# A change to a kernel

A Trainium2 kernel in Tile. Each change is traced through the code before it is run; then its result is given, and at the end why.

## The inputs

From the reference program:

~~~python
D_MODEL = 1024
BATCH = 1
SEQ = 256
DEPTH = 2
HEAD_DIM = 128
N_Q_HEADS = 8
N_KV_HEADS = 2
Q_PER_KV = N_Q_HEADS // N_KV_HEADS
ATTN_WIDTH = N_Q_HEADS * HEAD_DIM
KV_WIDTH = N_KV_HEADS * HEAD_DIM
WINDOW = 128
BLOCK = 128
ROPE_THETA = 10000.0
D_RNN = D_MODEL
N_RNN_BLOCKS = 8
RNN_BLOCK_W = D_RNN // N_RNN_BLOCKS
CONV_W = 4
LRU_C = 8.0
N_IN = ATTN_WIDTH + 2 * KV_WIDTH + 2 * D_RNN + 2 * D_MODEL
SPLITS = [ATTN_WIDTH,
          ATTN_WIDTH + KV_WIDTH,
          ATTN_WIDTH + 2 * KV_WIDTH,
          ATTN_WIDTH + 2 * KV_WIDTH + D_RNN,
          ATTN_WIDTH + 2 * KV_WIDTH + 2 * D_RNN,
          ATTN_WIDTH + 2 * KV_WIDTH + 2 * D_RNN + D_MODEL]
N_GROUPS = 4
EXPERTS_PER_GROUP = 8
N_EXPERTS = N_GROUPS * EXPERTS_PER_GROUP
TOP_K = 2
D_EXPERT = 512
MOE_BLOCK = 128
ALPHA = (2 * DEPTH) ** 0.25
BETA = (8 * DEPTH) ** -0.25
LN_EPS = 1e-5
kernel_name = "hybrid_gqa_rglru_hmoe_encoder"
~~~

The reference program's inputs, by name, type and shape:

~~~text
x: float32 [1, 256, 1024]
w_in: float32 [2, 1024, 5632]
w_sink: float32 [2, 8]
w_conv: float32 [2, 4, 1024]
b_conv: float32 [2, 1024]
w_rec_gate: float32 [2, 2, 8, 128, 128]
b_rec_gate: float32 [2, 2, 1024]
w_in_gate: float32 [2, 2, 8, 128, 128]
b_in_gate: float32 [2, 2, 1024]
lru_lambda: float32 [2, 2, 1024]
w_attn_o: float32 [2, 1024, 1024]
w_rnn_o: float32 [2, 1024, 1024]
w_out: float32 [2, 1024, 1024]
ln_g: float32 [2, 2, 1024]
ln_b: float32 [2, 2, 1024]
w_router_group: float32 [2, 1024, 4]
b_router_group: float32 [2, 4]
w_router_expert: float32 [2, 1024, 32]
b_router_expert: float32 [2, 32]
w_exp_gate: float32 [2, 32, 1024, 512]
w_exp_up: float32 [2, 32, 1024, 512]
w_exp_down: float32 [2, 32, 512, 1024]
~~~

## The kernel

This version passes the check below.

~~~python
import math
from contextlib import ExitStack
import numpy as np
import concourse.bass as bass
import concourse.tile as tile
from concourse import mybir
from concourse._compat import with_exitstack
F32 = mybir.dt.float32
F32R = mybir.dt.float32r
BF16 = mybir.dt.bfloat16
I32 = mybir.dt.int32
AF = mybir.ActivationFunctionType
OP = mybir.AluOpType
AX = mybir.AxisListType
ET = mybir.EngineType
PSUM = bass.MemoryType.PSUM
P = 128
DEPTH = 2
D = 1024
T = 256
KC = D // P
HD = 128
NH = 8
NKV = 2
NE = 32
NG = 4
NR = 64
EPG = 8
FE = 512
FC = FE // P
CAP = 32
ALPHA = (2 * DEPTH) ** 0.25
LN_EPS = 1e-5
LRU_C = 8.0
SCALE = HD ** -0.5
NEG = -1e30
ITEMS = (["k", "v", "q0", "q1", "xr0", "yr0", "q2", "q3", "xr1", "yr1", "xr2", "yr2", "xr3", "yr3"]
         + [f"g{w}{j}" for j in range(4) for w in "ar"] + [f"ao{j}" for j in range(4)]
         + ["rn0", "rn1", "out0", "rn2", "out1", "rn3", "out2", "out3"])
NI = len(ITEMS)
POS = {n: i for i, n in enumerate(ITEMS)}
IW = 2048
NSLOT = 5
GW = 1024
AW = 12288
PIECE = 4096
NHL = 3
SCRATCH = 1024
PIPE = 8
NW5 = 3
NW7 = 16
NW8 = 4
NW9 = (0, 8, 0)
NW1 = 4
NW2 = (0, 0)
NW3 = 3
NW14 = 2
NW10 = 2
NW11 = 2
NW12 = 2
NW13 = 2
NW4 = 4
HI_DVE = range(8, 48, 2)
C_ID, C_COS, C_SIN, C_IOTA, C_D32, C_D4, C_AID, C_FOLD, C_BIT = 0, 128, 384, 640, 768, 800, 804, 932, 968
NC32 = 1000
HALF = NE // 2
B_ID, B_MASK, B_U, B_ONE = 0, 128, 640, 768
NCBF = 769
S_CONV, S_CB, S_BR, S_BI, S_LAM = 0, 32, 40, 56, 72
NSM = 88
class Lane:
    def __init__(self):
        self.now = 0.0
        self.live = []
    def add(self, gen, delay=0.0):
        self.live.append([self.now + delay, gen])
    def run(self, gen_due=None):
        progress = True
        while progress:
            progress = False
            for it in sorted(self.live, key=lambda t: t[0]):
                if it[0] <= self.now:
                    try:
                        it[0] = self.now + next(it[1])
                    except StopIteration:
                        self.live.remove(it)
                    progress = True
    def flush(self, gen=None):
        while any(gen is None or it[1] is gen for it in self.live):
            self.now = max(self.now, min(it[0] for it in self.live))
            self.run()
@with_exitstack
def trunk(ctx: ExitStack, tc: tile.TileContext, x_in, mixw, gatew, small, sink, lngb, rw, rb, wg, wu, wd,
          c32, cbf, out):
    nc = tc.nc
    pe, ve, sc, gp, sp = nc.tensor, nc.vector, nc.scalar, nc.gpsimd, nc.sync
    const = ctx.enter_context(tc.tile_pool(name="const", bufs=1, side="left"))
    arena = ctx.enter_context(tc.tile_pool(name="arena", bufs=1, side="left", reuse_waits="tile"))
    x = const.tile([P, 2, D], F32, name="x")
    C = const.tile([P, NC32], F32, name="C")
    B = const.tile([P, NCBF], BF16, name="B")
    A = arena.tile([P, AW], F32, name="A")
    E = arena.tile([P, PIECE], F32, name="E")
    warm = const.tile([P, 4], F32, name="warm")
    ve.memset(warm, 1.0)
    sc.activation(warm[:, 1:2], warm[:, 0:1], AF.Tanh)
    epst = const.tile([P, 1], F32, name="epst")
    ve.memset(epst, LN_EPS)
    sp.dma_start(C[:, 0:C_COS], c32[:, 0:C_COS])
    for h in range(2):
        sp.dma_start(x[:, h, :], x_in[h * P:(h + 1) * P, :])
    ident = C[:, C_ID:C_ID + P]
    cosT = C[:, C_COS:C_COS + T]
    sinT = C[:, C_SIN:C_SIN + T]
    iota4 = C[:, C_IOTA:C_IOTA + P]
    d32 = C[:, C_D32:C_D32 + NE]
    d4 = C[:, C_D4:C_D4 + NG]
    aident = C[:, C_AID:C_AID + P]
    fold = C[:, C_FOLD:C_FOLD + NG + NE]
    bits = C[0:1, C_BIT:C_BIT + NE]
    identb = B[:, B_ID:B_ID + P]
    maskb = B[:, B_MASK:B_MASK + 2 * T].rearrange("p (q k) -> p q k", q=2)
    upper = B[:, B_U:B_U + P]
    onesb = B[:, B_ONE:B_ONE + 1].broadcast_to([P, P])
    sm = const.tile([P, NSM], F32, name="sm")
    sk = const.tile([P, NH], F32, name="sk")
    rwt = const.tile([P, KC, NR], F32, name="rw")
    rbt = const.tile([P, 1], F32, name="rb")
    lnc = const.tile([P, 2, KC], F32, name="lnc")
    def load_small(l):
        sp.dma_start(sm, small[l])
        sp.dma_start(sk, sink[l:l + 1, :].broadcast_to([P, NH]))
        sp.dma_start(rwt, rw[l].rearrange("(p k) n -> p k n", p=P))
        sp.dma_start(rbt, rb[l:l + 1, :].rearrange("o n -> n o"))
        sp.dma_start(lnc, lngb[l, 0].rearrange("j (p k) -> p j k", p=P))
    def pin(ins):
        return tc.keep_in_program_order(ins)
    def table(f):
        return pin(sc.activation(warm[:, 1:2], warm[:, 0:1], f))
    def keep_warm(ps, n, w=512):
        for _ in range(n):
            pin(pe.matmul(ps, identb, B[:, B_MASK:B_MASK + w], start=True, stop=True))
    spx = const.tile([P, 2, 16], F32, name="spx")
    hbx = const.tile([P, 32], F32, name="hbx")
    tmp = const.tile([P, 4, 16], F32, name="sptmp")
    nsk = const.tile([P, NH], F32, name="nsk")
    def prep(ps):
        for k in range(KC):
            pe.matmul(ps, rwt[:, k, :], lnc[:, 1, k:k + 1], start=(k == 0), stop=(k == KC - 1))
        ve.tensor_tensor(rbt[0:NR], rbt[0:NR], ps, OP.add)
        ve.tensor_tensor(rwt, rwt, lnc[:, 0, :, None].broadcast_to([P, KC, NR]), OP.mult)
        lam = sm[:, S_LAM:S_LAM + 16]
        ve.tensor_scalar(nsk[:, :], sk, -1.0, None, OP.mult)
        ve.tensor_scalar(hbx[:, :], sm[:, S_BR:S_BR + 32], 0.5, None, OP.mult)
        e, z, z2, r = (tmp[:, i, :] for i in range(4))
        ve.scalar_tensor_tensor(e, lam, -1.0, lam, OP.mult, OP.min)
        sc.activation(e, e, AF.Exp)
        ve.tensor_scalar(z, e, 2.0, None, OP.add)
        ve.reciprocal(z, z)
        ve.tensor_tensor(z, z, e, OP.mult)
        ve.tensor_tensor(z2, z, z, OP.mult)
        ve.tensor_scalar(r, z2, 1.0 / 15.0, 1.0 / 13.0, OP.mult, OP.add)
        for c in (1.0 / 11.0, 1.0 / 9.0, 1.0 / 7.0, 1.0 / 5.0, 1.0 / 3.0, 1.0):
            ve.tensor_tensor(r, r, z2, OP.mult)
            ve.tensor_scalar(r, r, c, None, OP.add)
        ve.scalar_tensor_tensor(r, z, 2.0, r, OP.mult, OP.mult)
        ve.tensor_scalar(z, lam, -1.0, 0.0, OP.mult, OP.max)
        ve.tensor_tensor(r, r, z, OP.add)
        ve.tensor_scalar(spx[:, 0, :], r, -LRU_C / 2, None, OP.mult)
        ve.tensor_scalar(spx[:, 1, :], r, LRU_C / 2, None, OP.mult)
    def aslot(i):
        return (i + 1) % NSLOT * IW
    def load_item(l, i, cs=slice(0, IW)):
        return sp.dma_start(A[:, aslot(i) + cs.start:aslot(i) + cs.stop], mixw[l, i][:, cs])
    def gslot(p):
        o = NSLOT * IW + (p % 2) * GW
        return A[:, o:o + GW]
    def load_gates(l, p):
        sp.dma_start(gslot(p), gatew[l, p])
    def halves(a):
        return [lambda j=j: a[:, 2 * j:2 * j + 2, :] for j in range(2)]
    def ln_stats(parts):
        st = const.tile([P, 2, 6], F32, tag="lnst", name="lnst", bufs=2)
        mv = const.tile([P, 5], F32, tag="lnmv", name="lnmv", bufs=2)
        for j in range(2):
            pin(ve.bn_stats(st[:, j, :], parts[j]()))
        pin(ve.bn_aggr(mv[:, 0:2], st))
        pin(sc.activation(mv[:, 2:3], mv[:, 1:2], AF.Sqrt, bias=epst))
        return mv
    def ln_r(mv):
        pin(ve.reciprocal(mv[:, 3:4], mv[:, 2:3]))
        pin(ve.scalar_tensor_tensor(mv[:, 4:5], mv[:, 0:1], -1.0, mv[:, 3:4], OP.mult, OP.mult))
    def ln_h(h, mv, dst):
        pin(sc.activation(dst, x[:, h, :], AF.Identity, bias=mv[:, 4:5], scale=mv[:, 3:4]))
    lns = const.tile([P, 4], F32, name="lns")
    def layer_norm(acc, gb, done):
        j4 = lambda a: a.rearrange("p (j c) -> p j c", j=4)
        def ln_a(h, mean, op):
            pin(ve.scalar_tensor_tensor(j4(x[:, h, :]), acc[h], mean, j4(gb[:, 0, :]), op, OP.mult))
        def ln_b(h, r, c0, c1):
            cs = slice(c0, c1)
            pin(ve.scalar_tensor_tensor(x[:, h, cs], x[:, h, cs], r, gb[:, 1, cs], OP.mult, OP.add))
            done(h, cs)
        total, nmean, dev, r = (lns[:, i:i + 1] for i in range(4))
        pin(sc.activation(j4(x[:, 1, :]), acc[1], AF.Copy, accum_out=total))
        pin(sc.activation(nmean, total, AF.Copy, scale=-1.0 / D))
        mv = ln_stats(halves(acc[0]))
        pin(sc.activation(j4(x[:, 1, :]), acc[1], AF.Square, bias=nmean, accum_out=dev))
        pin(sc.activation(dev, dev, AF.Sqrt, bias=epst, scale=1.0 / D))
        ln_a(0, mv[:, 0:1], OP.subtract)
        pin(ve.reciprocal(mv[:, 3:4], mv[:, 2:3]))
        ln_b(0, mv[:, 3:4], 0, D)
        ln_a(1, nmean, OP.add)
        pin(ve.reciprocal(r, dev))
        for q in range(2):
            ln_b(1, r, q * 512, q * 512 + 512)
    for b in range(2):
        load_item(0, 0, slice(b * 1024, b * 1024 + 1024))
    sp.dma_start(C[:, C_COS:], c32[:, C_COS:])
    sp.dma_start(B, cbf)
    load_item(0, 1)
    load_small(0)
    for i in range(2, NSLOT):
        load_item(0, i)
    ys = None
    for l in range(DEPTH):
        m0s, m1s, m2s, bs, es = (ExitStack() for _ in range(5))
        m0 = m0s.enter_context(tc.tile_pool(name=f"m0_{l}", bufs=1, side="right", reuse_waits="tile"))
        zps = m0s.enter_context(tc.tile_pool(name=f"zps{l}", bufs=4, space=PSUM, side="left", reuse_waits="tile"))
        m1 = m1s.enter_context(tc.tile_pool(name=f"m1_{l}", bufs=1, side="left", reuse_waits="tile"))
        X = arena.tile([P, 2 * PIECE], F32R, tag="X", name="xr")
        H = arena.tile([P, PIECE], F32R, tag="H", name="hr")
        xh, xl, ath, atl = (X[:, i * KC * T:(i + 1) * KC * T].rearrange("p (k t) -> p k t", k=KC)
                            for i in range(4))
        hgh, hgl = (H[:, i * KC * T:(i + 1) * KC * T].rearrange("p (k t) -> p k t", k=KC)
                    for i in range(2))
        kT = m1.tile([P, NKV, T], F32, name="kT")
        vt = m1.tile([P, 2, NKV * HD], F32, name="vt")
        qT = m1.tile([P, NH, T], F32, name="qT")
        L = Lane()
        def hilo(hi, lo, src):
            sc.copy(hi, src)
            ve.tensor_tensor(lo, src, hi.bitcast(F32), OP.subtract)
        def zt():
            return zps.tile([P, 2, T], F32, tag="z", name="z")
        def bigt():
            return bigp[0].tile([P, 1024], F32, tag="big", name="big")
        blocks = [(n, b) for n in ITEMS for b in range(2)]
        hl = {}
        nxt = {"split": 0, "load": NSLOT}
        def split(later=False):
            i = nxt["split"]
            if i >= len(blocks):
                return
            nxt["split"] += 1
            n, b = blocks[i]
            it = POS[n]
            o = aslot(it) + b * 1024
            src = A[:, o:o + 1024]
            h_ = m0.tile([P, 1024], F32R, tag="wh", name="wh", bufs=NHL)
            l_ = m0.tile([P, 1024], F32R, tag="wl", name="wl", bufs=NHL)
            hi_ = (ve.tensor_copy if i in HI_DVE else sc.copy)(h_, src)
            if later:
                pin(hi_)
            hl[i] = (h_, l_)
            def low():
                lo_ = ve.tensor_tensor(l_, src, h_.bitcast(F32), OP.subtract)
                if later:
                    pin(lo_)
                if b == 1:
                    if it + NSLOT < NI:
                        load_item(l, it + NSLOT)
                    if it in (NI - 4, NI - 2):
                        load_gu0(int(it == NI - 2), wu if it == NI - 2 else wg)
                    if it == NI - 1:
                        load_d(0)
            return low if later else low()
        def zblock(i, z, mh, ml):
            b = blocks[i][1]
            h_, l_ = hl.pop(i)
            hv = h_.rearrange("p (k n) -> p k n", k=KC)
            lv = l_.rearrange("p (k n) -> p k n", k=KC)
            trio = ((hv, mh), (lv, mh), (hv, ml))
            todo = [(k, *t) for t in trio for k in range(KC)] if not i else [(k, *t) for k in range(KC) for t in trio]
            for c, (k, w, m) in enumerate(todo):
                pe.matmul(z[:, b, :], w[:, k, :], m[:, k, :], start=(c == 0), stop=(c == len(todo) - 1))
            L.now += 2.6
        def rope(dst, z):
            t1 = m1.tile([P, 2, T], F32, tag="rt", name="rt", bufs=1)
            ve.tensor_tensor(dst, z, cosT[:, None, :].broadcast_to([P, 2, T]), OP.mult)
            for a, b in ((0, 64), (64, 0)):
                ve.tensor_tensor(t1[a:a + 64], z[b:b + 64], sinT[b:b + 64, None, :].broadcast_to([64, 2, T]), OP.mult)
            ve.tensor_tensor(dst, dst, t1, OP.add)
        def vblock(i, zs):
            b = blocks[i][1]
            h_, l_ = hl.pop(i)
            for h in range(2):
                for k in range(4):
                    ts_, ws = slice(h * P, (h + 1) * P), slice(k * 256, (k + 1) * 256)
                    for c, (m, w) in enumerate(((xh, h_), (xl, h_), (xh, l_))):
                        pe.matmul(zs[h][:, 0, :], m[:, 4 * b + k, ts_], w[:, ws], start=(b + k + c == 0),
                                  stop=(b == 1 and k == 3 and c == 2))
            L.now += 2.6
        def attend(g, qt):
            S = bigt().rearrange("p (h k) -> p h k", h=4)
            for j in range(4):
                pe.matmul(S[:, j, :], qT[:, 4 * g + j, qt * P:(qt + 1) * P], kT[:, g, :], start=True, stop=False)
                ks = slice(P - qt * P, 2 * P - qt * P)
                pe.matmul(S[:, j, ks], identb, maskb[:, qt, ks], start=False, stop=True)
            L.now += 2.2
            yield 2.0
            st = m1.tile([P, 4, 4], F32, tag="ast", name="ast", bufs=2)
            pr = m1.tile([P, 4, T], F32, tag="pr", name="pr", bufs=1)
            ve.tensor_reduce(st[:, 0, :], S, AX.X, OP.max)
            ve.scalar_tensor_tensor(st[:, 0, :], st[:, 0, :], -SCALE, nsk[:, 4 * g:4 * g + 4], OP.mult, OP.min)
            ve.tensor_tensor(st[:, 1, :], sk[:, 4 * g:4 * g + 4], st[:, 0, :], OP.add)
            for j in range(4):
                sc.activation(pr[:, j, :], S[:, j, :], AF.Exp, bias=st[:, 0, j:j + 1], scale=SCALE,
                              accum_out=st[:, 2, j:j + 1])
            sc.activation(st[:, 1, :], st[:, 1, :], AF.Exp)
            yield 2.6
            ve.tensor_tensor(st[:, 2, :], st[:, 2, :], st[:, 1, :], OP.add)
            ve.reciprocal(st[:, 3, :], st[:, 2, :])
            for j in range(4):
                ve.tensor_scalar(pr[:, j, :], pr[:, j, :], st[:, 3, j:j + 1], None, OP.mult)
            yield 5.2
            pt = bigt().rearrange("p (c h q) -> p c h q", c=2, h=4)
            for c in range(2):
                for j in range(4):
                    pe.transpose(pt[:, c, j, :], pr[:, j, c * P:(c + 1) * P], ident)
            L.now += 0.9
            yield 1.0
            pts = m1.tile([P, 2, 4, P], F32, tag="pts", name="pts", bufs=1)
            sc.copy(pts, pt)
            yield 4.0
            o = zps.tile([P, 4, P], F32, tag="z", name="ao")
            for c in range(2):
                pe.matmul(o, vt[:, c, g * P:(g + 1) * P], pts[:, c], start=(c == 0), stop=(c == 1))
            L.now += 1.7
            yield 2.0
            ts_ = slice(qt * P, (qt + 1) * P)
            hilo(ath[:, 4 * g:4 * g + 4, ts_], atl[:, 4 * g:4 * g + 4, ts_], o)
        def attend2(g):
            for qt in range(2):
                yield from attend(g, qt)
                yield 0.0
        def conv(cp, z):
            xc = m1.tile([P, 2, T], F32, tag="xc", name="xc", bufs=2)
            for b in range(2):
                cb = 2 * cp + b
                cw = [sm[:, S_CONV + 8 * t + cb:S_CONV + 8 * t + cb + 1] for t in range(4)]
                sc.activation(xc[:, b, :], z[:, b, :], AF.Identity, bias=sm[:, S_CB + cb:S_CB + cb + 1], scale=cw[2])
                ve.scalar_tensor_tensor(xc[:, b, 2:T], z[:, b, 0:T - 2], cw[0], xc[:, b, 2:T], OP.mult, OP.add)
                ve.scalar_tensor_tensor(xc[:, b, 1:T], z[:, b, 0:T - 1], cw[1], xc[:, b, 1:T], OP.mult, OP.add)
                ve.scalar_tensor_tensor(xc[:, b, 0:T - 1], z[:, b, 1:T], cw[3], xc[:, b, 0:T - 1], OP.mult, OP.add)
            return xc
        def rnn(cp, xc, yz):
            gy = m1.tile([P, 2, T], F32, tag="gy", name="gy", bufs=2)
            sc.activation(gy, yz, AF.Gelu_apprx_tanh)
            gw = gslot(cp).rearrange("p (k d b n) -> p k d b n", k=2, d=2, b=2)
            tr = m1.tile([P, 2, 2, T], F32, tag="tr", name="tr", bufs=2)
            ti = m1.tile([P, 2, 2, T], F32, tag="ti", name="ti", bufs=2)
            for b in range(2):
                cb = 2 * cp + b
                G = bigt().rearrange("p (k d t) -> p k d t", k=2, d=2)
                for kd in range(2):
                    for d in range(2):
                        pe.matmul(G[:, kd, d, :], gw[:, kd, d, b, :], xc[:, b, :], start=True, stop=True)
                L.now += 1.75
                if b == 1 and cp + 2 < 4:
                    load_gates(l, cp + 2)
                yield 1.0
                for kd, dst in ((0, tr), (1, ti)):
                    for d in range(2):
                        c = 16 * kd + 8 * d + cb
                        sc.activation(dst[:, b, d, :], G[:, kd, d, :], AF.Tanh, bias=hbx[:, c:c + 1], scale=0.5)
                yield 2.0
            while cp and cp - 1 not in rdone:
                yield 1.0
            th = m1.tile([P, 2, 2, T], F32, tag="th", name="th", bufs=1)
            a2 = m1.tile([P, 2, 2, T], F32, tag="a2", name="a2", bufs=1)
            for f, dst, w in ((AF.Tanh, th, 1), (AF.Exp, tr, 0)):
                for b in range(2):
                    for d in range(2):
                        s = spx[:, w, 8 * d + 2 * cp + b:8 * d + 2 * cp + b + 1]
                        sc.activation(dst[:, b, d, :], tr[:, b, d, :], f, bias=s, scale=s)
                yield 2.6
            sc.activation(a2, tr, AF.Square)
            for b in range(2):
                ve.scalar_tensor_tensor(ti[:, b], ti[:, b], 1.0, xc[:, b:b + 1, :].broadcast_to([P, 2, T]), OP.add, OP.mult)
            yield 2.6
            ve.scalar_tensor_tensor(a2, a2, 1.0, th, OP.add, OP.mult)
            yield 2.6
            sc.activation(a2, a2, AF.Sqrt, scale=2.0 ** 100)
            yield 2.6
            ve.scalar_tensor_tensor(ti, a2, 2.0 ** -51, ti, OP.mult, OP.mult)
            for b in range(2):
                ve.tensor_tensor_scan(th[:, b, 0, :], tr[:, b, 0, :], ti[:, b, 0, :], 0.0, OP.mult, OP.add)
                ve.tensor_tensor_scan(th[:, b, 1, ::-1], tr[:, b, 1, ::-1], ti[:, b, 1, ::-1], 0.0, OP.mult, OP.add)
                yield 2.6
            ve.tensor_tensor(th[:, :, 0, :], th[:, :, 0, :], th[:, :, 1, :], OP.add)
            ve.tensor_tensor(th[:, :, 0, :], th[:, :, 0, :], gy, OP.mult)
            yield 2.0
            hilo(hgh[:, 2 * cp:2 * cp + 2, :], hgl[:, 2 * cp:2 * cp + 2, :], th[:, :, 0, :])
            rdone.add(cp)
        rdone = set()
        ms = {}
        def load_gu0(i, w):
            pin(sp.dma_start(A[:, i * PIECE:(i + 1) * PIECE], w[l, 0].rearrange("(p k) f -> p (k f)", p=P)))
        guslot = [A[:, 0:2 * PIECE], None, None, None]
        dslot = [A[:, 2 * PIECE:3 * PIECE], E, None]
        def load_gu(e):
            s = guslot[e % 4]
            for i, w in ((0, wg), (1, wu)):
                pin(sp.dma_start(s[:, i * PIECE:(i + 1) * PIECE], w[l, e].rearrange("(p k) f -> p (k f)", p=P)))
        def load_d(e):
            parts = 2 if e == NE - 1 else 1
            w = PIECE // parts
            for i in range(parts):
                cs = slice(i * w, i * w + w)
                pin(sp.dma_start(dslot[e % 3][:, cs], wd[l, e].rearrange("(p c) n -> p (c n)", p=P)[:, cs]))
        lows = []
        warm_ps = zps.tile([P, 512], F32, tag="z", name="scr")
        if not l:
            for _ in range(NW9[2]):
                pin(pe.matmul(warm_ps[:, 0:P], ident, ident, start=True, stop=True))
        else:
            table(AF.Sqrt)
            lows.append(split(True))
            keep_warm(warm_ps, NW7)
            layer_norm(acc, gb, lambda h, cs: None)
            ys.close()
            lows += [split(True) for _ in range(NHL - 2)]
        ys = ExitStack()
        bigp = [m1s.enter_context(tc.tile_pool(name=f"big{l}", bufs=2, space=PSUM, side="right", reuse_waits="tile"))]
        xlo = []
        for h in range(2):
            big = bigp[0].tile([P, 2, 4, P], F32, tag="big", name="xtp")
            for k4 in range(2):
                ps = big[:, k4]
                for j in range(4):
                    k = 4 * k4 + j
                    pin(pe.transpose(ps[:, j, :], x[:, h, k * P:(k + 1) * P], ident))
                hi, lo = (t[:, 4 * k4:4 * k4 + 4, h * P:(h + 1) * P] for t in (xh, xl))
                xlo.append((hi, lo, ps))
            if l and not h:
                keep_warm(warm_ps, NW8)
            if not l:
                for _ in range(NW9[h]):
                    pin(pe.matmul(warm_ps[:, 0:P], ident, ident, start=True, stop=True))
        for c, (hi, lo, ps) in enumerate(xlo):
            if c == 3 and l:
                lows.pop(0)()
            pin((ve.tensor_copy if c == 3 else sc.copy)(hi, ps))
            if not l:
                pin(ve.tensor_tensor(lo, ps, hi.bitcast(F32), OP.subtract))
        for hi, lo, ps in xlo if l else ():
            pin(ve.tensor_tensor(lo, ps, hi.bitcast(F32), OP.subtract))
        for f in lows:
            f()
        while nxt["split"] < NHL - 1:
            split()
        for p in range(2):
            load_gates(l, p)
        if l:
            load_item(l, 4)
        load_d(1)
        acc = gb = m2 = None
        at_gens, rn_gens = [], []
        zcur = None
        for i, (n, b) in enumerate(blocks):
            kind = n.rstrip("0123")
            j = int(n[-1]) if n[-1].isdigit() else 0
            if kind in ("xr", "yr") and j >= 2:
                while j - 2 not in rdone:
                    L.flush(rn_gens[j - 2])
            if n == "ao0" and b == 0:
                L.flush()
                m1s.close()
                ops = m2s.enter_context(tc.tile_pool(name=f"ops{l}", bufs=1, space=PSUM, side="right", reuse_waits="tile"))
                bp = bs.enter_context(tc.tile_pool(name=f"bp{l}", bufs=1, side="left", reuse_waits="tile"))
                guslot[1] = bp.tile([P, 2 * PIECE], F32, name="gu1")
                load_gu(1)
                m2 = m2s.enter_context(tc.tile_pool(name=f"m2_{l}", bufs=1, side="left", reuse_waits="tile"))
                gb = m2.tile([P, 2, D], F32, name="gb1")
                sp.dma_start(gb, lngb[l, 0:1].broadcast_to([P, 2, D]))
                acc = [[ops.tile([P, 512], F32, name=f"acc{h}{q}") for q in range(2)] for h in range(2)]
            if kind == "out":
                mh, ml = ms[j][2:]
                todo = [(b, h, q) for h in range(2) for q in range(2)]
                if n == "out3":
                    todo = [(bb, h, q) for h in range(2) for q in range(2) for bb in range(2)] if b else []
                for bb, h, q in todo:
                    h_, l_ = hl[i - b + bb]
                    ts_, ns, o = slice(h * P, (h + 1) * P), slice(q * 512, (q + 1) * 512), acc[h][q]
                    pe.matmul(o, mh[:, bb, ts_], h_[:, ns], start=(n == "out0" and bb == 0), stop=False)
                    pe.matmul(o, ml[:, bb, ts_], h_[:, ns], start=False, stop=False)
                    pe.matmul(o, mh[:, bb, ts_], l_[:, ns], start=False, stop=(n == "out3" and bb == 1))
                L.now += 2.6
            elif kind == "v":
                if b == 0:
                    zcur = [zt(), zt()]
                vblock(i, zcur)
            else:
                if b == 0:
                    zcur = zt()
                mh, ml = {"ao": (ath, atl), "rn": (hgh, hgl)}.get(kind, (xh, xl))
                zblock(i, zcur, mh, ml)
            split()
            if b == 1:
                if n == "ao3":
                    guslot[2] = arena.tile([P, 2 * PIECE], F32, tag="X", name="gu2")
                    load_gu(2)
            if not l and n == "k" and b == 1:
                prep(zps.tile([P, 512], F32, tag="z", name="ps")[0:NR, 0:1])
            if b == 1:
                z = zcur
                if kind == "k":
                    rope(kT, z)
                elif kind == "v":
                    for h in range(2):
                        sc.copy(vt[:, h, :], z[h][:, 0, :])
                elif kind == "q":
                    rope(qT[:, 2 * j:2 * j + 2, :], z)
                    if j % 2:
                        at_gens.append(attend2(j // 2))
                        L.add(at_gens[-1], 4.0)
                elif kind == "xr":
                    xcur = conv(j, z)
                elif kind == "yr":
                    rn_gens.append(rnn(j, xcur, z))
                    L.add(rn_gens[-1], 0.0)
                elif kind == "ga":
                    sga = m0.tile([P, 2, T], F32, tag="sga", name="sga", bufs=4)
                    sc.activation(sga, z, AF.Tanh, scale=0.5)
                    ms[j] = [sga]
                elif kind == "gr":
                    sgr = m0.tile([P, 2, T], F32, tag="sgr", name="sgr", bufs=4)
                    sc.activation(sgr, z, AF.Tanh, scale=0.5)
                    ms[j].append(sgr)
                elif kind == "ao":
                    ve.scalar_tensor_tensor(ms[j][0], ms[j][0], 1.0, z, OP.add, OP.mult)
                elif kind == "rn":
                    sga, sgr = ms[j]
                    ve.scalar_tensor_tensor(sgr, sgr, 1.0, z, OP.add, OP.mult)
                    ve.tensor_tensor(sga, sga, sgr, OP.add)
                    mh = m2.tile([P, 2, T], F32R, tag="mh", name="mh", bufs=2)
                    ml = m2.tile([P, 2, T], F32R, tag="ml", name="ml", bufs=2)
                    sc.activation(mh, sga, AF.Copy, scale=0.5)
                    ve.scalar_tensor_tensor(ml, sga, 0.5, mh.bitcast(F32), OP.mult, OP.subtract)
                    ms[j] += [mh, ml]
            L.run()
        table(AF.Sqrt)
        m0s.close()
        ep = es.enter_context(tc.tile_pool(name=f"ep{l}", bufs=1, side="right", reuse_waits="tile"))
        eps = es.enter_context(tc.tile_pool(name=f"eps{l}", bufs=4, space=PSUM, side="left", reuse_waits="tile"))
        guslot[3] = ep.tile([P, 2 * PIECE], F32, name="gu3")
        load_gu(3)
        def misc():
            return eps.tile([P, 512], F32, tag="misc", name="misc")
        dslot[2] = H = arena.tile([P, PIECE], F32, tag="H", name="hf")
        xn = H[:, 0:2 * D].rearrange("p (h d) -> p h d", h=2)
        xT = H[:, 2 * D:].rearrange("p (h k t) -> p h k t", h=2, k=KC)
        scr = misc()
        lg = misc()[:, 0:72].rearrange("p (h n) -> p h n", h=2)
        keep_warm(scr, NW1)
        def flip(h):
            for k4 in range(2):
                ps = misc()
                for j in range(4):
                    pin(pe.transpose(ps[:, j * P:(j + 1) * P], xn[:, h, 4 * k4 + j::KC], ident))
                o, i_ = xT[:, h, 4 * k4:4 * k4 + 4, :], ps.rearrange("p (j t) -> p j t", j=4)
                pin((ve.tensor_copy if k4 else sc.copy)(o, i_))
        lt = ep.tile([P, 2, P], F32, name="lt")
        neg, one = ep.tile([P, NG], F32, name="neg"), ep.tile([P, NE], F32, name="one")
        pin(ve.memset(neg, NEG))
        pin(ve.memset(one, 1.0))
        def logits(h):
            keep_warm(scr, NW2[h])
            ps = misc()[:, 0:P]
            for k in range(KC):
                o = k % 2 * NR
                pin(pe.matmul(ps[o:o + NR], rwt[:, k, :], xT[:, h, k, :], start=(k < 2), stop=(k >= KC - 2),
                              tile_position=(0, o)))
            pin(ve.tensor_scalar(lt[:, h, :], ps, rbt, None, OP.add))
        def logits_fold(h):
            pin(pe.matmul(lg[:, h, :], lt[:, h, :], fold, start=True, stop=True))
        def residual(h, q):
            v = x[:, h, q * 512:(q + 1) * 512]
            pin(ve.scalar_tensor_tensor(v, v, ALPHA, acc[h][q], OP.mult, OP.add))
            return v
        mv = []
        for h in range(2):
            mv.append(ln_stats([lambda q=q: residual(h, q) for q in range(2)]))
            ln_r(mv[h])
            if h:
                flip(0)
            ln_h(h, mv[h], xn[:, h])
        logits(0)
        for h in range(2):
            gp.tensor_tensor(x[:, h, :], xn[:, h], gb[:, 0, :], OP.mult)
            if h:
                flip(1)
            gp.tensor_tensor(x[:, h, :], x[:, h, :], gb[:, 1, :], OP.add)
        logits_fold(0)
        logits(1)
        logits_fold(1)
        load_d(2)
        m2s.close()
        yps_ = ys.enter_context(tc.tile_pool(name=f"yacc{l}", bufs=1, space=PSUM, side="right", reuse_waits="tile"))
        et = es.enter_context(tc.tile_pool(name=f"et{l}", bufs=1, side="right", reuse_waits="tile"))
        yacc = yps_.tile([P, 4, 2, 256], F32, name="yacc")
        acc = [yacc[:, :, h, :] for h in range(2)]
        def acc_init(h):
            for j in range(4):
                pin(pe.matmul(yacc[:, j, h, :], aident, x[:, h, j * 256:(j + 1) * 256], start=(h == 0), stop=False))
        acc_init(0)
        keep_warm(scr, NW3)
        acc_init(1)
        keep_warm(scr, NW14)
        table(AF.Exp)
        W, R = (ep.tile([P, 2, NE], F32, name=n) for n in ("W", "R"))
        g4, ge, el, oh0, oh1, ab, sc_ = ([ep.tile([P, n], t, name=f"{nm}{h}") for h in range(2)] for nm, n, t in (
            ("g4", NG, F32), ("ge", NG, F32), ("el", NE, F32), ("oh0", NE, F32), ("oh1", NE, F32), ("ab", NE, BF16),
            ("rs", 4, F32)))
        gm, m1_, m2_, t0, t1, t2 = ([ep.tile([P, 1], F32, name=f"{nm}{h}") for h in range(2)]
                                    for nm in ("gm", "mx1", "mx2", "t0", "t1", "t2"))
        def pick(h):
            gl = lg[:, h, 0:NG]
            yield lambda: ve.tensor_reduce(gm[h], gl, AX.X, OP.max)
            yield lambda: ve.scalar_tensor_tensor(g4[h], gl, gm[h], d4, OP.is_equal, OP.mult)
            yield lambda: ve.tensor_reduce(t0[h], g4[h], AX.X, OP.max)
            yield lambda: ve.scalar_tensor_tensor(g4[h], g4[h], t0[h], neg, OP.is_lt, OP.mult)
            yield lambda: ve.tensor_tensor(el[h].rearrange("p (g e) -> p g e", g=NG),
                                   lg[:, h, NG:].rearrange("p (g e) -> p g e", g=NG),
                                   g4[h][:, :, None].broadcast_to([P, NG, EPG]), OP.add)
            yield lambda: ve.tensor_reduce(m1_[h], el[h], AX.X, OP.max)
            yield lambda: ve.scalar_tensor_tensor(oh0[h], el[h], m1_[h], d32, OP.is_equal, OP.mult)
            yield lambda: ve.tensor_reduce(t1[h], oh0[h], AX.X, OP.max)
            yield lambda: ve.scalar_tensor_tensor(oh0[h], oh0[h], t1[h], one, OP.is_equal, OP.mult)
            yield lambda: ve.scalar_tensor_tensor(el[h], oh0[h], 2.0 * NEG, el[h], OP.mult, OP.add)
            yield lambda: ve.tensor_reduce(m2_[h], el[h], AX.X, OP.max)
            yield lambda: ve.scalar_tensor_tensor(oh1[h], el[h], m2_[h], d32, OP.is_equal, OP.mult)
            yield lambda: ve.tensor_reduce(t2[h], oh1[h], AX.X, OP.max)
            yield lambda: ve.scalar_tensor_tensor(ab[h], oh1[h], t2[h], oh0[h], OP.is_equal, OP.add)
        for steps in zip(pick(0), pick(1)):
            for f in steps:
                pin(f())
        rp = misc()[:, 0:96].rearrange("p (h n) -> p h n", h=3)
        pe.matmul(rp[:, 0, :], upper, ab[0], start=True, stop=True)
        pe.matmul(rp[:, 1, :], onesb, ab[0], start=True, stop=False)
        pe.matmul(rp[:, 1, :], upper, ab[1], start=False, stop=True)
        pe.matmul(rp[:, 2, :], onesb, ab[0], start=True, stop=False)
        pe.matmul(rp[:, 2, :], onesb, ab[1], start=False, stop=True)
        for h in range(2):
            ve.scalar_tensor_tensor(ge[h], lg[:, h, 0:NG], gm[h], one[:, 0:NG], OP.subtract, OP.mult)
            ve.tensor_tensor(sc_[h][:, 0:1], m2_[h], m1_[h], OP.subtract)
            sc.activation(ge[h], ge[h], AF.Exp)
            sc.activation(sc_[h][:, 0:1], sc_[h][:, 0:1], AF.Exp)
        for h in range(2):
            pin(ve.scalar_tensor_tensor(R[:, h], rp[:, h, :], 1.0, ab[h], OP.add, OP.mult))
        mask = et.tile([1, 2], I32, name="mask")
        count = et.tile([1, NE], I32, name="count")
        fl = et.tile([1, NE], F32, name="fl")
        mf = et.tile([1, 2], F32, name="mf")
        def flags():
            n = rp[0:1, 2, :]
            pin(ve.scalar_tensor_tensor(fl, n, CAP + 0.5, bits, OP.is_gt, OP.mult))
            pin(ve.tensor_reduce(mf, fl.rearrange("p (h n) -> p h n", h=2), AX.X, OP.add))
            pin(ve.tensor_copy(mask, mf))
            pin(ve.tensor_copy(count, n))
        def router_rest():
            for h in range(2):
                dm, gv, w1, w2 = (sc_[h][:, i:i + 1] for i in range(4))
                pin(ve.tensor_reduce(gv, ge[h], AX.X, OP.add))
                pin(ve.scalar_tensor_tensor(w1, dm, 1.0, gv, OP.add, OP.mult))
                pin(ve.reciprocal(w1, w1))
                pin(ve.tensor_tensor(w2, w1, dm, OP.mult))
                pin(ve.tensor_scalar(oh1[h], oh1[h], t2[h], w2, OP.is_equal, OP.mult))
                pin(ve.scalar_tensor_tensor(W[:, h], oh0[h], w1, oh1[h], OP.mult, OP.add))
        def onehot(r, t=""):
            oh = et.tile([P, 2, CAP], F32, tag="oh" + t, name="oh", bufs=1 if t else 2)
            for h in range(2):
                pin(ve.tensor_scalar(oh[:, h], iota4[:, 0:CAP], r[h], None, OP.is_equal))
            return oh
        def ranks(e):
            return [R[:, h, e:e + 1] for h in range(2)]
        keep_warm(scr, NW4)
        last = {}
        def gather(oh, t=""):
            ps = misc()
            for h in range(2):
                for j in range(4):
                    last["pe"] = pe.matmul(ps[32 * j:32 * j + 32, 0:2 * P], oh[:, h], x[:, h, j * 256:(j + 1) * 256],
                                           start=(h == 0), stop=(h == 1), tile_position=(0, 32 * j))
            xg = et.tile([P, KC, CAP], F32, tag="xg" + t, name="xg", bufs=1)
            last["ve"] = pin(ve.transpose(xg, ps[:, 0:2 * P].rearrange("p (m k) -> p k m", k=KC)))
            return xg
        def spread(r, e, t=""):
            pws = et.tile([P, 2, P], F32, tag="pws" + t, name="pws", bufs=1)
            pw = et.tile([P, T], F32, tag="pw" + t, name="pw", bufs=1)
            tp = misc()
            for h in range(2):
                ve.tensor_scalar(pws[:, h], iota4, r[h], W[:, h, e:e + 1], OP.is_equal, OP.mult)
                last["pe"] = pe.transpose(tp[:, h * P:(h + 1) * P], pws[:, h], ident)
            last["ve"] = ve.tensor_copy(pw, tp[:, 0:T])
            return pw
        def views(e):
            return (guslot[e % 4].rearrange("p (w k f) -> p w k f", w=2, k=KC),
                    dslot[e % 3].rearrange("p (c n) -> p c n", c=FC))
        def expert_gu(e, xg, then=None):
            Wgu, Wd = views(e)
            gu = misc()
            for k in range(KC):
                for j in range(4):
                    ins = pe.matmul(gu[32 * j:32 * j + 32, 0:2 * P], xg[:, k, :],
                              Wgu[:, :, k, j * P:(j + 1) * P], start=(k == 0), stop=(k == KC - 1),
                              tile_position=(0, 32 * j))
                    if then and not k and not j:
                        then(e, ins)
            return gu
        def expert_mid(gu, t="", hp=None):
            sg = et.tile([P, P], F32, tag="sg" + t[:1], name="esg", bufs=1)
            sc.activation(sg, gu[:, 0:P], AF.Silu)
            ve.tensor_tensor(sg, sg, gu[:, P:2 * P], OP.mult)
            if hp is None:
                hp = et.tile([P, FC, CAP], F32, tag="hp" + t, name="hp", bufs=1)
            last["ve"] = ve.transpose(hp, sg.rearrange("p (m c) -> p c m", c=FC))
            return hp
        def expert_down(e, hp, t=""):
            Wgu, Wd = views(e)
            yp = misc()
            for c in range(FC):
                for j in range(4):
                    last["pe"] = pe.matmul(yp[32 * j:32 * j + 32, 0:256], hp[:, c, :],
                                           Wd[:, c, j * 256:(j + 1) * 256], start=(c == 0), stop=(c == FC - 1),
                                           tile_position=(0, 32 * j))
            y = et.tile([P, 256], F32, tag="y" + t, name="y", bufs=1)
            last["sc"] = sc.copy(y[:, 0:P], yp[:, 0:P])
            last["ve"] = ve.tensor_copy(y[:, P:], yp[:, P:256])
            return y
        def combine(pw, y, last, then=None):
            for r in range(2):
                for j in range(4):
                    h, g = r, slice(32 * j, 32 * j + 32)
                    ins = pe.matmul(yacc[:, j, h, :], pw[g, h * P:(h + 1) * P], y[g, :], start=False, stop=last and r == 1,
                                    tile_position=(32 * j, 0))
                    if then:
                        then(ins)
                        then = None
        def after_all():
            st = ExitStack()
            for n in last:
                st.enter_context(tc.issue_after(last[n].ins))
            return st
        def hint(e, ins):
            with tc.issue_after(ins.ins):
                tc.mark_branch_hint_location(f"over{l}_{e}", hint="LikelyTaken", engines=[ET.PE])
        def beyond(e, b, n):
            rb = et.tile([P, 2], F32, tag=f"rb{n}", name="rb", bufs=1)
            ve.tensor_scalar(rb, R[:, :, e], -float(CAP * b), None, OP.add)
            r = [rb[:, h:h + 1] for h in range(2)]
            return r, onehot(r, f"o{n}")
        def extra_up(e, oho, n):
            return expert_mid(expert_gu(e, gather(oho, "o")), f"o{n}")
        def extra_down(e, r, hp):
            po = spread(r, e, "o")
            combine(po, expert_down(e, hp, "o"), False)
        def overflow(e, release):
            table(AF.Silu)
            r1, oh1_ = beyond(e, 1, 1)
            r2, oh2_ = beyond(e, 2, 2)
            h1 = extra_up(e, oh1_, 1)
            n = nc.values_load(count[0:1, e:e + 1], min_val=0, max_val=T)
            def more(b):
                if b * CAP < T:
                    with tc.If(n > b * CAP):
                        r, oho = beyond(e, b, 3)
                        extra_down(e, r, extra_up(e, oho, 3))
                        more(b + 1)
            h2 = et.tile([P, FC, CAP], F32, tag="hpo2", name="hp", bufs=1)
            with tc.If(n > 2 * CAP):
                expert_mid(expert_gu(e, gather(oh2_, "o")), "o", h2)
                more(3)
            release()
            extra_down(e, r1, h1)
            with tc.If(n > 2 * CAP):
                extra_down(e, r2, h2)
        gb = A[:, 0:2 * D].rearrange("p (j d) -> p j d", j=2)
        GB = et.tile([16, P], F32, name="GB")
        gbw = et.tile([P, 2 * D], F32, name="gbw")
        def bcast_gb(i):
            ps = misc()
            for r in range(4 * i, 4 * i + 4):
                pe.matmul(ps[:, r % 4 * P:(r % 4 + 1) * P], ident[0:16, r:r + 1].broadcast_to([16, P]), GB,
                          start=True, stop=True)
            sc.copy(gbw[:, i * 512:(i + 1) * 512], ps)
        oh = onehot(ranks(0))
        flags()
        xg = gather(oh)
        oh = onehot(ranks(1))
        router_rest()
        table(AF.Silu)
        gu = expert_gu(0, xg, lambda e, ins: hint(0, ins))
        if l + 1 < DEPTH:
            load_small(l + 1)
        with after_all():
            masks = [nc.values_load(mask[0:1, i:i + 1], min_val=0, max_val=2 ** HALF - 1) for i in range(2)]
        pw = y = None
        for e in range(NE):
            with tc.If((masks[e // HALF] >> (e % HALF)) & 1, preferred_fallthrough_block=True, label=f"over{l}_{e}") as arm:
                overflow(e, lambda: e + 4 < NE and load_gu(e + 4))
            if e + 4 < NE:
                with arm.Else():
                    load_gu(e + 4)
            ahead = (lambda ins, e=e: hint(e + 1, ins)) if e + 1 < NE else None
            table(AF.Silu)
            hp = expert_mid(gu)
            if e:
                combine(pw, y, False, ahead)
                ahead = None
            if e + 1 < NE:
                xg = gather(oh)
                if ahead:
                    ahead(last["pe"])
            if e + 2 < NE:
                oh = onehot(ranks(e + 2))
            pw = spread(ranks(e), e)
            if e == 4 and l + 1 < DEPTH:
                prep(misc()[0:NR, 0:1])
            y = expert_down(e, hp)
            if e + 3 < NE:
                load_d(e + 3)
            if e == 8:
                pin(sp.dma_start(GB, lngb[l, 1].rearrange("j (q d) -> (j q) d", d=P)))
            if e in range(NE - 12, NE - 8):
                bcast_gb(e - NE + 12)
            if e == NE - 4:
                for j in range(2):
                    sc.copy(gb[:, j, :], gbw[:, j * D:(j + 1) * D])
                for i in range(3 if l + 1 < DEPTH else 0):
                    pin(load_item(l + 1, i))
            if e == NE - 2 and l + 1 < DEPTH:
                pin(load_item(l + 1, 3))
            if e + 1 < NE:
                gu = expert_gu(e + 1, xg)
        combine(pw, y, True)
        es.close()
        bs.close()
    table(AF.Sqrt)
    layer_norm(acc, gb, lambda h, cs: sp.dma_start(out[h * P:(h + 1) * P, cs], x[:, h, cs]))
    ys.close()
def _consts():
    import ml_dtypes
    c = np.zeros((P, NC32), np.float32)
    c[:, C_ID:C_ID + P] = np.eye(P)
    inv = (np.float32(10000.0) ** (-np.arange(0, HD, 2, dtype=np.float32) / np.float32(HD))).astype(np.float32)
    ang = np.arange(T, dtype=np.float32)[None, :] * inv[:, None]
    c[:, C_COS:C_COS + T] = np.concatenate([np.cos(ang)] * 2, 0)
    c[:, C_SIN:C_SIN + T] = np.concatenate([np.sin(ang), -np.sin(ang)], 0)
    c[:, C_IOTA:C_IOTA + P] = np.arange(P) % CAP + 1
    c[:, C_D32:C_D32 + NE] = NE - np.arange(NE)
    c[:, C_D4:C_D4 + NG] = NG - np.arange(NG)
    c[:, C_AID:C_AID + P] = np.eye(P) * np.float32(ALPHA)
    c[:, C_BIT:C_BIT + NE] = 2.0 ** (np.arange(NE) % HALF)
    for o in (0, NR):
        c[o:o + NG + NE, C_FOLD:C_FOLD + NG + NE] = np.eye(NG + NE)
    b = np.zeros((P, NCBF), np.float32)
    b[:, B_ID:B_ID + P] = np.eye(P)
    q = np.arange(P)[:, None, None] + P * np.arange(2)[None, :, None]
    k = np.arange(T)[None, None, :]
    b[:, B_MASK:B_MASK + 2 * T] = np.where(np.abs(q - k) <= 128, 0.0, NEG).reshape(P, 2 * T)
    b[:, B_U:B_U + P] = np.arange(P)[:, None] < np.arange(P)[None, :]
    b[:, B_ONE] = 1.0
    return c, b.astype(ml_dtypes.bfloat16)
def _layout(a):
    w_in = a["w_in"]
    cols = {}
    off = 0
    for n, w, cnt in (("q", 256, 4), ("k", 256, 1), ("v", 256, 1), ("xr", 256, 4), ("yr", 256, 4), ("ga", 256, 4), ("gr", 256, 4)):
        for j in range(cnt):
            cols[n + (str(j) if cnt > 1 else "")] = off
            off += w
    mw = np.empty((DEPTH, NI, P, IW), np.float32)
    def colblock(w, o):
        return w[:, o:o + 256].reshape(KC, P, 2, P).transpose(1, 2, 0, 3).reshape(P, IW)
    for l in range(DEPTH):
        for i, n in enumerate(ITEMS):
            if n == "v":
                mw[l, i] = w_in[l][:, cols[n]:cols[n] + 256].reshape(KC, P, 256).transpose(1, 0, 2).reshape(P, IW)
            elif n in cols:
                mw[l, i] = colblock(w_in[l], cols[n])
            elif n[:2] == "ao":
                mw[l, i] = colblock(a["w_attn_o"][l], 256 * int(n[2]))
            elif n[:2] == "rn":
                mw[l, i] = colblock(a["w_rnn_o"][l], 256 * int(n[2]))
            else:
                j = int(n[3])
                mw[l, i] = a["w_out"][l][256 * j:256 * j + 256].reshape(2, P, D).transpose(1, 0, 2).reshape(P, IW)
    gw = np.stack([a["w_rec_gate"], a["w_in_gate"]], 1).reshape(DEPTH, 2, 2, 4, 2, P, P)
    gw = gw.transpose(0, 3, 5, 1, 2, 4, 6).reshape(DEPTH, 4, P, GW)
    def chan(v):
        return v.reshape(DEPTH, -1, P).transpose(0, 2, 1)
    small = np.concatenate([chan(a["w_conv"]), chan(a["b_conv"]), chan(a["b_rec_gate"]), chan(a["b_in_gate"]),
                            chan(a["lru_lambda"])], 2)
    lngb = np.stack([a["ln_g"], a["ln_b"]], 2)
    rw = np.zeros((DEPTH, D, NR), np.float32)
    rw[:, :, 0:NG], rw[:, :, NG:NG + NE] = a["w_router_group"], a["w_router_expert"]
    rb = np.zeros((DEPTH, P), np.float32)
    rb[:, 0:NG], rb[:, NG:NG + NE] = a["b_router_group"], a["b_router_expert"]
    c32, cbf = _consts()
    return [a["x"].reshape(T, D), mw, gw, small, a["w_sink"], lngb, rw, rb, a["w_exp_gate"], a["w_exp_up"],
            a["w_exp_down"], c32, cbf]
def kernel(**inputs):
    import concourse.bacc as _bacc
    from concourse.bass_utils import run_bass_kernel_spmd as _run
    a = {k: np.ascontiguousarray(v) for k, v in inputs.items()}
    nc = _bacc.Bacc("TRN2", target_bir_lowering=False, num_devices=1, dynamic_dma_scratch_size=SCRATCH)
    arrays, args = {}, []
    for i, v in enumerate(_layout(a)):
        v = np.ascontiguousarray(v)
        arrays[f"in_{i}_dram"] = v
        args.append(nc.dram_tensor(f"in_{i}_dram", v.shape, mybir.dt.from_np(v.dtype), kind="ExternalInput").ap())
    args.append(nc.dram_tensor("out_0_dram", (T, D), F32, kind="ExternalOutput").ap())
    with tile.TileContext(nc) as tc:
        trunk(tc, *args)
    r = _run(nc, [arrays], core_ids=[0])
    return np.asarray(r.results[0]["out_0_dram"]).reshape(1, T, D)
~~~

## The check

Each version is built for the chip and then run in the instruction-level simulator with its race detector on. The run must end, and the outputs must be finite and agree with the reference within bounds. A version can fail by a data race, a semaphore race, a deadlock, NaN or inf, wrong values, a read of memory that it has not written, or a refusal by the build. The simulator fills memory that was never written with NaN and refuses most reads of bytes that still belong to an earlier tile. Tile gives a tile its slot at its first write; tiles of one tag take their slots in the order in which the code first writes them, while other ready work may be reordered; a deadlock over slots is found when the kernel is built. The race detector takes semaphore waits and drains, with what follows from them, as order. Queue order serves between TensorE's matmuls and transposes, except in the row-tile case below; on another engine it does not order a compute instruction's write after an earlier compute instruction's read, whatever the distance. It also counts as data races, when nothing orders them, two engines on one PSUM bank and 32-partition quadrant, reads included; two matmuls from different row tiles of one tiling mode into one bank and quadrant; and two Pool instructions in which different Q7 cores both read or both write the same 16 partitions, the cores being counted from each operand's start partition. A wait on an engine's compute instruction covers its earlier compute instructions. Most reads of SBUF or PSUM bytes last written under another tensor's name are refused, padding included.

## Change 1, to the kernel above

~~~diff
--- before.py
+++ after.py
@@ -408,7 +408,7 @@
         def load_gu0(i, w):
             pin(sp.dma_start(A[:, i * PIECE:(i + 1) * PIECE], w[l, 0].rearrange("(p k) f -> p (k f)", p=P)))
         guslot = [A[:, 0:2 * PIECE], None, None, None]
-        dslot = [A[:, 2 * PIECE:3 * PIECE], E, None]
+        dslot = [A[:, 2 * PIECE:3 * PIECE], E, None, None]
         def load_gu(e):
             s = guslot[e % 4]
             for i, w in ((0, wg), (1, wu)):
@@ -418,7 +418,7 @@
             w = PIECE // parts
             for i in range(parts):
                 cs = slice(i * w, i * w + w)
-                pin(sp.dma_start(dslot[e % 3][:, cs], wd[l, e].rearrange("(p c) n -> p (c n)", p=P)[:, cs]))
+                pin(sp.dma_start(dslot[e % 4][:, cs], wd[l, e].rearrange("(p c) n -> p (c n)", p=P)[:, cs]))
         lows = []
         warm_ps = zps.tile([P, 512], F32, tag="z", name="scr")
         if not l:
@@ -571,7 +571,7 @@
                     pin(pe.transpose(ps[:, j * P:(j + 1) * P], xn[:, h, 4 * k4 + j::KC], ident))
                 o, i_ = xT[:, h, 4 * k4:4 * k4 + 4, :], ps.rearrange("p (j t) -> p j t", j=4)
                 pin((ve.tensor_copy if k4 else sc.copy)(o, i_))
-        lt = ep.tile([P, 2, P], F32, name="lt")
+        lt = m2.tile([P, 2, P], F32, name="lt")
         neg, one = ep.tile([P, NG], F32, name="neg"), ep.tile([P, NE], F32, name="one")
         pin(ve.memset(neg, NEG))
         pin(ve.memset(one, 1.0))
@@ -609,6 +609,8 @@
         m2s.close()
         yps_ = ys.enter_context(tc.tile_pool(name=f"yacc{l}", bufs=1, space=PSUM, side="right", reuse_waits="tile"))
         et = es.enter_context(tc.tile_pool(name=f"et{l}", bufs=1, side="right", reuse_waits="tile"))
+        dslot[3] = et.tile([P, PIECE], F32, name="d3")
+        load_d(3)
         yacc = yps_.tile([P, 4, 2, 256], F32, name="yacc")
         acc = [yacc[:, :, h, :] for h in range(2)]
         def acc_init(h):
@@ -686,6 +688,8 @@
         def ranks(e):
             return [R[:, h, e:e + 1] for h in range(2)]
         keep_warm(scr, NW4)
+        pws = et.tile([P, 2, P], F32, name="pws")
+        sg = et.tile([P, P], F32, name="esg")
         last = {}
         def gather(oh, t=""):
             ps = misc()
@@ -697,7 +701,6 @@
             last["ve"] = pin(ve.transpose(xg, ps[:, 0:2 * P].rearrange("p (m k) -> p k m", k=KC)))
             return xg
         def spread(r, e, t=""):
-            pws = et.tile([P, 2, P], F32, tag="pws" + t, name="pws", bufs=1)
             pw = et.tile([P, T], F32, tag="pw" + t, name="pw", bufs=1)
             tp = misc()
             for h in range(2):
@@ -707,7 +710,7 @@
             return pw
         def views(e):
             return (guslot[e % 4].rearrange("p (w k f) -> p w k f", w=2, k=KC),
-                    dslot[e % 3].rearrange("p (c n) -> p c n", c=FC))
+                    dslot[e % 4].rearrange("p (c n) -> p c n", c=FC))
         def expert_gu(e, xg, then=None):
             Wgu, Wd = views(e)
             gu = misc()
@@ -720,7 +723,6 @@
                         then(e, ins)
             return gu
         def expert_mid(gu, t="", hp=None):
-            sg = et.tile([P, P], F32, tag="sg" + t[:1], name="esg", bufs=1)
             sc.activation(sg, gu[:, 0:P], AF.Silu)
             ve.tensor_tensor(sg, sg, gu[:, P:2 * P], OP.mult)
             if hp is None:
@@ -788,13 +790,12 @@
                 extra_down(e, r2, h2)
         gb = A[:, 0:2 * D].rearrange("p (j d) -> p j d", j=2)
         GB = et.tile([16, P], F32, name="GB")
-        gbw = et.tile([P, 2 * D], F32, name="gbw")
         def bcast_gb(i):
             ps = misc()
             for r in range(4 * i, 4 * i + 4):
-                pe.matmul(ps[:, r % 4 * P:(r % 4 + 1) * P], ident[0:16, r:r + 1].broadcast_to([16, P]), GB,
-                          start=True, stop=True)
-            sc.copy(gbw[:, i * 512:(i + 1) * 512], ps)
+                pin(pe.matmul(ps[:, r % 4 * P:(r % 4 + 1) * P], ident[0:16, r:r + 1].broadcast_to([16, P]), GB,
+                          start=True, stop=True))
+            pin(sc.copy(gb[:, i // 2, i % 2 * 512:(i % 2 + 1) * 512], ps))
         oh = onehot(ranks(0))
         flags()
         xg = gather(oh)
@@ -829,15 +830,14 @@
             if e == 4 and l + 1 < DEPTH:
                 prep(misc()[0:NR, 0:1])
             y = expert_down(e, hp)
-            if e + 3 < NE:
-                load_d(e + 3)
+            if e + 4 < NE:
+                load_d(e + 4)
             if e == 8:
                 pin(sp.dma_start(GB, lngb[l, 1].rearrange("j (q d) -> (j q) d", d=P)))
-            if e in range(NE - 12, NE - 8):
-                bcast_gb(e - NE + 12)
+            if NE - 4 <= e < NE - 2:
+                for i in range(2):
+                    bcast_gb(2 * (e - NE + 4) + i)
             if e == NE - 4:
-                for j in range(2):
-                    sc.copy(gb[:, j, :], gbw[:, j * D:(j + 1) * D])
                 for i in range(3 if l + 1 < DEPTH else 0):
                     pin(load_item(l + 1, i))
             if e == NE - 2 and l + 1 < DEPTH:
~~~

### Trace

1. Hunks in order.
 - `dslot` grows to four entries, with `None` in the fourth until later.
 - `load_d` indexes `e % 4`.
 - `lt` (1,024 bytes per partition) moves from pool `ep` to pool `m2`.
 - After `et` opens, `dslot[3]` becomes tile `d3` (16,384 bytes) and `load_d(3)` is issued.
 - `pws` and `sg` become one tile each in `et`, replacing tags `pws`/`pwso` and `sg`/`sgo`.
 - `views` indexes `e % 4`.
 - `gbw` goes. `bcast_gb` is pinned and copies PSUM straight into `gb`, a view of `A[:, 0:2048]`.
 - The prefetch becomes `load_d(e + 4)`, and `bcast_gb` moves to e = 28 and 29, two calls each.

2. Is every down weight loaded before use, and into a free slot? `load_d(0)` comes from `split` at the last item, `load_d(1)` follows the gate loads, `load_d(2)` follows `dslot[2] = H`, and `load_d(3)` follows `dslot[3]`.
 In the loop, e=0 loads 4 into slot 0 after `y = expert_down(e, hp)` has read slot 0. e=13 loads 17 into slot 1 after expert 13. e=27 loads 31 into slot 3, in two halves, and e≥28 loads nothing.
 Every index 0..31 is loaded once, and the slot it takes was last read by the expert emitted just before. `overflow(e)` also uses `views(e)`, but sits at the head of iteration e, ahead of the reload. Tile orders the write after those reads. Indices agree.

3. Does `load_item` in layer 0 overwrite a live slot of A? Items 0, 1, 2 go to `aslot` 2048, 4096 and 6144, up to 8192, at e=28. `guslot[0]` is A[0:8192], last read by `expert_gu(28)` (emitted at the end of e=27) and by `overflow(28)`, both earlier.
 Item 3 goes to 8192..10240 at e=30. `dslot[0]` is A[8192:12288], and its last expert is now 28 (28 % 4 = 0); experts 29, 30 and 31 use E, H and d3. The region is free by then.

4. Does `bcast_gb` write the right part of `gb`, at a safe time? The argument is `2 * (e - NE + 4) + i`: 0 and 1 at e=28, 2 and 3 at e=29. `gb[:, i // 2, i % 2 * 512 ...]` gives (0,0), (0,512), (1,0), (1,512). The rows r = 4i..4i+3 of `GB` are j*8+q, so rows 0–7 are gain and 8–15 bias, which matches.
 The destination A[0:2048] held expert 28's gate weights, with reads already emitted. No `load_gu` targets slot 0 after e=24. Item 4, whose `aslot` is 0, is loaded in the next layer only after `layer_norm`.
 `GB` is loaded at e=8. The copy is ScalarE reading PSUM and writing fp32 SBUF, which is legal. Values and order hold.

5. Can the two extra `misc()` tiles in an iteration, with pins, close a cycle on the four-buffer ring? At e=28 the order is: gather, spread, down, bcast 0, bcast 1, then `gu` of 29. Each bcast tile is released by its own `sc.copy`, which depends on its matmuls and on earlier reads of A, and through its pin on earlier ScalarE work. The ring is first written in code order, and every pin points the same way. Thus program order itself is a schedule that finishes.

6. `lt` in `m2`: is it used after the close? Its writer is `ve.tensor_scalar(lt[:, h, :], ps, rbt, ...)` and its reader is `logits_fold`; the last call, `logits_fold(1)`, precedes `m2s.close()`. All 128 rows of `ps` are written by the two column tiles at 0 and 64. No stale use.

7. `d3` may lie over bytes of `m2`, including `gb1` and `lt`. Is its DMA ordered after their readers? Both pools have `reuse_waits="tile"`, so the write waits for the earlier tiles' accessors, among them the GpSimd products with `gb[:, 0, :]` and sums with `gb[:, 1, :]`, the fold matmuls, and the `out` matmuls on `mh`/`ml`.
 Could the pinned SP load block something those need? They need x, xn, `gb1` and `rwt`; xn is computed from x on chip, and the DMAs behind x, `gb1` and `rwt` are all earlier. The next pinned SP loads are for later experts. No cycle.

8. SBUF total per partition, with tiles padded to 32 bytes.
 - const: 8192+4000+1568+32+32+352+32+2048+32+64+128+128+256+32+128+64+32 = 17,120.
 - arena: 49,152+16,384+32,768+16,384 = 114,688, so 131,808.
 - `bp`: 32,768, so 164,576.
 - `ep` without `lt`: 32,768+32+128+512+128+768+128+64+384 = 34,912, so 199,488.
 - `et`: d3 16,384; flags 320; oh 512; overflow oh 768; xg pair 2048; pws 1024; sg 512; pw pair 2048; four hp 2048; y pair 2048; rb 96; GB 512: 28,320.
 Total 227,808.

9. The limit: 229,376 less the `SCRATCH` of 1,024 is about 228,200, leaving about 400. The unchanged mixer phase gives a cross-check.
 - m1: 2048+2048+8192+2048+128+4096+4096+4096+4096+8192+8192+4096+4096 = 55,424.
 - m0: 24,576 for wh/wl and 16,384 for sga/sgr = 40,960.
 With 131,808 that phase is 228,192, and it already builds, so 227,808 fits as well. Finer padding only shrinks the expert phase more, since it holds more small tiles.
 `m2` at 17,408 with `bp` and `m0` makes 222,944; with `ep` it makes 216,896. Space suffices.

10. Shared `pws` and `sg`: does a conditional use disturb an outside one? At e=0 the first write of `sg` may be inside `overflow(0)`, under `tc.If`. Every later user writes first: `sc.activation(sg, ...)` covers [P,P], and `spread` writes both `pws[:, h]` before each transpose. So whether or not the arm runs, no stale byte is read.
 No value lives across the arm: expert e-1's `pws` was consumed by transposes into `pw`, and `sg` by the transpose into `hp`; `pw`/`pwo`, `y`/`yo` and `hp`/`hpo` stay separate. The write-after-read pairs (PE reads `pws`, VectorE reads `sg`) are tracked tile accesses, and an If is scheduled as one unit. `h2` already crosses from one If into another the same way. Clean on what is printed.

11. Next layer: m0 at 40,960 on the right reaches over `ep` and part of `et`; the last reader of `d3` is `expert_down(31)`. H's last reader is now expert 30, and E's is expert 29, before layer 1's `load_d(1)`. The pool and tag waits cover the new readers. `lt` and `d3` are rebuilt per layer, and `dslot` is reset per layer.

12. Weighing: no fault was found. The riskiest new access is the `d3` DMA over the just-closed `m2`, closed by `reuse_waits="tile"`. Next comes the tight SBUF total, closed by the larger mixer phase. The direct write into `gb` is closed by `expert_gu(28)` standing ahead of it. A small doubt remains over tiles first written inside an If and reused outside. The forecast is a pass.

Verdict before the run: it passes the check (chance of passing: 86 in 100).

### Result

The version deadlocked.

~~~text
DeadlockException: Deadlock detected!
Tile misc_2868 (needed by I-2846, BassTileConditionalBlock from kernel.py::812) is waiting for a slot of tag 'misc' (without tag= or offset=, a tile's tag is its name) of pool 'eps0' (bufs=4); only 1 of that tag's slots is held (by misc_2779), but this control-flow block can't start until as many are free as its body uses.
If the tiles on a line above must be live at the same time, raise bufs= for their tag or give some of them another tag.
  line 925, in kernel: with tile.TileContext(nc) as tc:
~~~

## Trying a fix

The message's block I-2846 needs `misc_2868`. `misc_2779` holds one of four `misc` slots, leaving three, too few for the body; the block is likely `overflow` under `tc.If`, and the holder likely `gu`. `gu = expert_gu(...)` stands before the arm, `expert_mid(gu)` after it. With tags `sg` and `sgo`, the unpinned Silu and product could run ahead of the arm and free `gu`. The change's single `sg` is also written inside `overflow`, so those readers must follow the arm, which waits for their slot. Step 5 took program order as a schedule, but it keeps `gu` across the arm. The repair chosen here is to separate main and overflow scratch for `sg`. Reusing `pws[:, 0]` for the overflow costs no bytes. Shared `pws` itself holds no `misc` across an arm: `spread` finishes on one side.

~~~diff
--- before.py
+++ after.py
@@ -690,5 +690,4 @@
         keep_warm(scr, NW4)
         pws = et.tile([P, 2, P], F32, name="pws")
-        sg = et.tile([P, P], F32, name="esg")
         last = {}
         def gather(oh, t=""):
@@ -724,4 +723,5 @@
             return gu
         def expert_mid(gu, t="", hp=None):
+            sg = pws[:, 0] if t else et.tile([P, P], F32, tag="sg", name="esg", bufs=1)
             sc.activation(sg, gu[:, 0:P], AF.Silu)
             ve.tensor_tensor(sg, sg, gu[:, P:2 * P], OP.mult)
~~~

The main path's `sg` again has no tie to the arm, so Silu and the product can release `gu` first. Each overflow use of `pws[:, 0]` ends in its transpose into `hp` before `spread` rewrites it, and no `misc` tile must cross a nested If. The total stays 227,808 bytes against about 228,200. Remaining risks are `pws` first written inside an arm, and the new `d3` and direct `gb` writes, which the build failure may have hidden. A pass is likely. Chance of passing: 83 in 100.

The patched version passed the check.

The pass confirms that giving the main path its own `sg` removes the deadlock, and that `pws` can stay shared; the patched version was not run on a chip. The patch cures the fault for the check and keeps the space saving. It gives up an overlap in the overflow path, where the next Silu must now follow the transposes that read `pws`.

## Why change 1 failed

The deciding rule comes with the message: a control-flow block starts only when as many slots of a tag are free as its body uses. Before the change `"sg" + t[:1]` named two tags, so the main path's Silu and product shared no scratch with the arm and could be ordered ahead of it. Their only protection was that independence; no pin or program order supplied it.

On a chip. The build stops while the instructions are being ordered, so no program exists and nothing reaches a chip.

The trace in hindsight. Step 10 reached the right lines and closed them wrongly. It asked whether the bytes of the shared scratch were stale or still live, not what `misc` slot the later code had to release, and "The write-after-read pairs (PE reads `pws`, VectorE reads `sg`) are tracked tile accesses, and an If is scheduled as one unit" was taken as safety. For `sg` those two facts put the outer activation behind the block; for `pws` they did no harm, as the patched version shows. The `h2` precedent concerned SBUF data and holds no PSUM slot.

Step 5 is false as well: "program order itself is a schedule that finishes". It followed the ring through e=28 and did not ask what is live when the next arm is reached.

The line `gu = expert_gu(0, xg, ...)` before the loop, `bufs=4` on `eps`, and the removed `t[:1]` tag stood in the code before the run. That the block needs its whole count of slots free at once came only with the message. Step 12's doubt over tiles shared with an If was close, but was not followed. Step 8's sum of 227,808 recounts correctly, and the patched version keeps it.

To carry over. When a change makes one tile serve both a conditional body and the code after it, check whether that later code must release a slot of a tag the body also uses, since, as the message puts it, the control-flow block can't start until as many of that tag's slots are free as its body uses.
